# Semaphore waits guarding reuse of the block-inverse buffers by the gate tiles on the scalar engine

A Trainium2 kernel in raw Bass, reviewed for correctness before it was run.

## The reference

~~~python
import math
import jax, jax.numpy as jnp
from jax import lax
import numpy as np
D_MODEL = 1024
BATCH = 1
SEQ = 512
DEPTH = 1
DEC_BATCH = 8
DEC_SEQ = 1
PAST_LEN = 4096
PAGE_SIZE = 128
A_WIDTH = D_MODEL
A_GROUPS = 8
A_GROUP_DIM = A_WIDTH // A_GROUPS
A_CHUNK = 128
B_DK = 128
B_DV = 128
B_HEADS = D_MODEL // B_DV
B_QK = B_HEADS * B_DK
B_V = B_HEADS * B_DV
C_QKV = 2 * B_QK + B_V
B_CONV = 4
B_CHUNK = 64
N_MEM = 256
M_HEADS = 4
M_HEAD_DIM = D_MODEL // M_HEADS
M_Q = M_HEADS * M_HEAD_DIM
N_GROUPS = 4
EXP_PER_GROUP = 8
N_EXPERTS = N_GROUPS * EXP_PER_GROUP
TOP_K = 2
D_EXPERT = 512
EPS = 1e-6
PROJ_SIZES = (A_WIDTH, A_WIDTH, C_QKV, B_V, B_HEADS, B_HEADS, M_Q, 3 * D_MODEL)
PROJ_WIDTH = 2 * A_WIDTH + C_QKV + B_V + 2 * B_HEADS + M_Q + 3 * D_MODEL
kernel_name = 'hybrid_gmlp_gdn_memxattn_hiermoe_step'
F32 = jnp.float32
def split_cols(t, sizes):
    out, start = [], 0
    for s in sizes:
        out.append(t[..., start:start + s])
        start += s
    return out
def rmsnorm(x, g):
    xf = x.astype(F32)
    y = xf * lax.rsqrt(jnp.mean(xf * xf, axis=-1, keepdims=True) + EPS) * g.astype(F32)
    return y.astype(x.dtype)
def l2norm(t):
    tf = t.astype(F32)
    return tf * lax.rsqrt(jnp.sum(tf * tf, axis=-1, keepdims=True) + EPS)
def chunk_spatial_gate(u, v, w_s, b_s):
    bsz, L, _ = v.shape
    pad = (-L) % A_CHUNK
    n = (L + pad) // A_CHUNK
    vc = jnp.pad(v, ((0, 0), (0, pad), (0, 0))).reshape(bsz, n, A_CHUNK, A_GROUPS, A_GROUP_DIM)
    causal = jnp.tril(jnp.ones((A_CHUNK, A_CHUNK), bool))
    ws = jnp.where(causal, w_s, 0.0).astype(v.dtype)
    sv = jnp.einsum('gij,bnjgc->bnigc', ws, vc) + b_s.T.astype(v.dtype)[None, None, :, :, None]
    sv = sv.reshape(bsz, n * A_CHUNK, A_WIDTH)[:, :L]
    return u * sv
def gated_delta_rule(q, k, v, g, beta, s0):
    bsz, L, H, _ = q.shape
    dv = v.shape[-1]
    C = math.gcd(B_CHUNK, L)
    n = L // C
    def chunks(t):
        return t.reshape(bsz, n, C, H, -1).transpose(1, 0, 3, 2, 4)
    def chunks_h(t):
        return t.reshape(bsz, n, C, H).transpose(1, 0, 3, 2)
    qc, kc, vc = chunks(q), chunks(k), chunks(v)
    gc, bc = chunks_h(g), chunks_h(beta)
    G = jnp.cumsum(gc, axis=-1)
    incl = jnp.tril(jnp.ones((C, C), bool))
    strict = jnp.tril(jnp.ones((C, C), bool), -1)
    decay = jnp.where(incl, jnp.exp(jnp.where(incl, G[..., :, None] - G[..., None, :], 0.0)), 0.0)
    kb = kc * bc[..., None]
    m = jnp.where(strict, jnp.einsum('nbhik,nbhjk->nbhij', kb, kc) * decay, 0.0)
    rhs = jnp.concatenate([vc * bc[..., None], kb * jnp.exp(G)[..., None]], axis=-1)
    sol = lax.linalg.triangular_solve(m + jnp.eye(C, dtype=m.dtype), rhs,
                                      left_side=True, lower=True, unit_diagonal=True)
    vt, wk = sol[..., :dv], sol[..., dv:]
    attn = jnp.einsum('nbhik,nbhjk->nbhij', qc, kc) * decay
    qg = qc * jnp.exp(G)[..., None]
    kd = kc * jnp.exp(G[..., -1:] - G)[..., None]
    gl = jnp.exp(G[..., -1])
    def step(S, xs):
        vt_i, wk_i, attn_i, qg_i, kd_i, gl_i = xs
        u = vt_i - jnp.einsum('bhck,bhkv->bhcv', wk_i, S)
        o = jnp.einsum('bhck,bhkv->bhcv', qg_i, S) + jnp.einsum('bhij,bhjv->bhiv', attn_i, u)
        S = S * gl_i[..., None, None] + jnp.einsum('bhck,bhcv->bhkv', kd_i, u)
        return S, o
    s_new, o = lax.scan(step, s0, (vt, wk, attn, qg, kd, gl))
    o = o.transpose(1, 0, 3, 2, 4).reshape(bsz, L, H, dv)
    return o, s_new
def memory_kv(mem, norm_mem, w_mem_kv):
    bsz = mem.shape[0]
    kv = rmsnorm(mem, norm_mem) @ w_mem_kv
    mk, mv = split_cols(kv, (M_Q, M_Q))
    return (mk.reshape(bsz, N_MEM, M_HEADS, M_HEAD_DIM), mv.reshape(bsz, N_MEM, M_HEADS, M_HEAD_DIM))
def memory_attend(q_m, mem_k, mem_v):
    bsz, L, _ = q_m.shape
    q = q_m.reshape(bsz, L, M_HEADS, M_HEAD_DIM)
    s = jnp.einsum('blhd,bmhd->bhlm', q, mem_k.astype(q.dtype)).astype(F32) * (M_HEAD_DIM ** -0.5)
    pr = jax.nn.softmax(s, axis=-1).astype(q.dtype)
    o = jnp.einsum('bhlm,bmhd->blhd', pr, mem_v.astype(q.dtype))
    return o.reshape(bsz, L, M_Q)
def hier_moe(h, p):
    bsz, L, D = h.shape
    t = h.reshape(-1, D)
    grp_logits = (t @ p['w_router_group'] + p['b_router_group']).astype(F32)
    grp_prob = jax.nn.softmax(grp_logits, axis=-1)
    g_idx = jnp.argmax(grp_logits, axis=-1)
    p_g = jnp.take_along_axis(grp_prob, g_idx[:, None], axis=-1)
    exp_logits = (t @ p['w_router_expert'] + p['b_router_expert']).astype(F32)
    exp_logits = exp_logits.reshape(-1, N_GROUPS, EXP_PER_GROUP)
    in_grp = jnp.take_along_axis(exp_logits, g_idx[:, None, None], axis=1)[:, 0]
    top_v, top_i = lax.top_k(in_grp, TOP_K)
    w_top = jax.nn.softmax(top_v, axis=-1) * p_g
    w_exp = jnp.sum(jax.nn.one_hot(top_i, EXP_PER_GROUP, dtype=F32) * w_top[..., None], axis=1)
    combine = (jax.nn.one_hot(g_idx, N_GROUPS, dtype=F32)[:, :, None] * w_exp[:, None, :]).astype(h.dtype)
    y = jnp.zeros_like(t)
    for gi in range(N_GROUPS):
        gate = jnp.einsum('td,edf->tef', t, p['w_exp_gate'][gi])
        up = jnp.einsum('td,edf->tef', t, p['w_exp_up'][gi])
        act = jax.nn.silu(gate) * up * combine[:, gi, :, None]
        y = y + jnp.einsum('tef,efd->td', act, p['w_exp_down'][gi])
    return y.reshape(bsz, L, D)
def hybrid_layer(x, mem_k, mem_v, s0, conv_buf, p):
    bsz, L, _ = x.shape
    h = rmsnorm(x, p['norm_mix'])
    proj = h @ p['w_in']
    a_u, a_v, qkv_pre, z, beta_l, alpha_l, q_m, gate_l = split_cols(proj, PROJ_SIZES)
    a_u = jax.nn.gelu(a_u)
    a_v = rmsnorm(jax.nn.gelu(a_v), p['norm_a_v'])
    o_a = chunk_spatial_gate(a_u, a_v, p['w_s'], p['b_s'])
    ext = jnp.concatenate([conv_buf.astype(qkv_pre.dtype), qkv_pre], axis=1)
    conv = sum(p['w_conv'][j] * ext[:, j:j + L] for j in range(B_CONV))
    new_buf = ext[:, L:]
    qkv = jax.nn.silu(conv)
    q, k, v = split_cols(qkv, (B_QK, B_QK, B_V))
    q = l2norm(q.reshape(bsz, L, B_HEADS, B_DK)) * (B_DK ** -0.5)
    k = l2norm(k.reshape(bsz, L, B_HEADS, B_DK))
    v = v.reshape(bsz, L, B_HEADS, B_DV).astype(F32)
    beta = jax.nn.sigmoid(beta_l.astype(F32))
    g = -jnp.exp(p['a_log'].astype(F32)) * jax.nn.softplus(alpha_l.astype(F32) + p['dt_bias'].astype(F32))
    o_b, s_new = gated_delta_rule(q, k, v, g, beta, s0.astype(F32))
    o_b = rmsnorm(o_b.astype(x.dtype), p['norm_gdn_out']) * jax.nn.silu(z.reshape(bsz, L, B_HEADS, B_DV))
    o_b = o_b.reshape(bsz, L, B_V)
    o_c = memory_attend(q_m, mem_k, mem_v)
    gates = jax.nn.sigmoid((gate_l + p['b_gate']).astype(F32)).astype(x.dtype)
    g_a, g_b, g_c = split_cols(gates, (D_MODEL, D_MODEL, D_MODEL))
    x = x + (g_a * o_a + g_b * o_b + g_c * o_c) @ p['w_o']
    x = x + hier_moe(rmsnorm(x, p['norm_ffn']), p)
    return x, s_new.astype(s0.dtype), new_buf, a_v
def setup_inputs(seed: int = 0) -> dict:
    key = jax.random.key(seed)
    ks = jax.random.split(key, 32)
    def nrm(k, shape, scale=1.0):
        return jax.random.normal(k, shape, F32) * scale
    def gain(k, shape):
        return 1.0 + 0.1 * jax.random.normal(k, shape, F32)
    dt = jnp.exp(jax.random.uniform(ks[10], (DEPTH, B_HEADS), F32, math.log(1e-3), math.log(1e-1)))
    return {
        'x_prompt': nrm(ks[0], (BATCH, SEQ, D_MODEL)),
        'x_sample': nrm(ks[1], (DEC_BATCH, DEC_SEQ, D_MODEL)),
        'mem_prompt': nrm(ks[2], (BATCH, N_MEM, D_MODEL)),
        'cache_mem_k': nrm(ks[3], (DEPTH, DEC_BATCH, N_MEM, M_HEADS, M_HEAD_DIM)),
        'cache_mem_v': nrm(ks[4], (DEPTH, DEC_BATCH, N_MEM, M_HEADS, M_HEAD_DIM)),
        'state_gdn': nrm(ks[5], (DEPTH, DEC_BATCH, B_HEADS, B_DK, B_DV), 0.3),
        'state_conv': nrm(ks[6], (DEPTH, DEC_BATCH, B_CONV - 1, C_QKV)),
        'norm_mix': gain(ks[7], (DEPTH, D_MODEL)),
        'w_in': nrm(ks[8], (DEPTH, D_MODEL, PROJ_WIDTH), D_MODEL ** -0.5),
        'b_gate': nrm(ks[9], (DEPTH, 3 * D_MODEL), 0.1),
        'w_s': nrm(ks[11], (DEPTH, A_GROUPS, A_CHUNK, A_CHUNK), A_CHUNK ** -0.5),
        'b_s': nrm(ks[12], (DEPTH, A_GROUPS, A_CHUNK), 0.1),
        'norm_a_v': gain(ks[13], (DEPTH, A_WIDTH)),
        'w_conv': nrm(ks[14], (DEPTH, B_CONV, C_QKV), B_CONV ** -0.5),
        'a_log': jnp.log(jax.random.uniform(ks[15], (DEPTH, B_HEADS), F32, 1.0, 16.0)),
        'dt_bias': dt + jnp.log(-jnp.expm1(-dt)),
        'norm_gdn_out': gain(ks[16], (DEPTH, B_DV)),
        'norm_mem': gain(ks[17], (DEPTH, D_MODEL)),
        'w_mem_kv': nrm(ks[18], (DEPTH, D_MODEL, 2 * M_Q), D_MODEL ** -0.5),
        'w_o': nrm(ks[19], (DEPTH, D_MODEL, D_MODEL), D_MODEL ** -0.5),
        'norm_ffn': gain(ks[20], (DEPTH, D_MODEL)),
        'w_router_group': nrm(ks[21], (DEPTH, D_MODEL, N_GROUPS), D_MODEL ** -0.5),
        'b_router_group': nrm(ks[22], (DEPTH, N_GROUPS), 0.01),
        'w_router_expert': nrm(ks[23], (DEPTH, D_MODEL, N_EXPERTS), D_MODEL ** -0.5),
        'b_router_expert': nrm(ks[24], (DEPTH, N_EXPERTS), 0.01),
        'w_exp_gate': nrm(ks[25], (DEPTH, N_GROUPS, EXP_PER_GROUP, D_MODEL, D_EXPERT), D_MODEL ** -0.5),
        'w_exp_up': nrm(ks[26], (DEPTH, N_GROUPS, EXP_PER_GROUP, D_MODEL, D_EXPERT), D_MODEL ** -0.5),
        'w_exp_down': nrm(ks[27], (DEPTH, N_GROUPS, EXP_PER_GROUP, D_EXPERT, D_MODEL), D_EXPERT ** -0.5),
        'norm_final': gain(ks[28], (D_MODEL,)),
    }
def reference(x_prompt, x_sample, mem_prompt, cache_mem_k, cache_mem_v, state_gdn, state_conv,
              norm_mix, w_in, b_gate, w_s, b_s, norm_a_v, w_conv, a_log, dt_bias, norm_gdn_out,
              norm_mem, w_mem_kv, w_o, norm_ffn, w_router_group, b_router_group, w_router_expert,
              b_router_expert, w_exp_gate, w_exp_up, w_exp_down, norm_final):
    bp = x_prompt.shape[0]
    y_p, y_s = x_prompt, x_sample
    mk_list, mv_list, sp_list, cp_list, ss_list, cs_list, vs_list = [], [], [], [], [], [], []
    for l in range(DEPTH):
        p = dict(norm_mix=norm_mix[l], w_in=w_in[l], b_gate=b_gate[l], w_s=w_s[l], b_s=b_s[l],
                 norm_a_v=norm_a_v[l], w_conv=w_conv[l], a_log=a_log[l], dt_bias=dt_bias[l],
                 norm_gdn_out=norm_gdn_out[l], w_o=w_o[l], norm_ffn=norm_ffn[l],
                 w_router_group=w_router_group[l], b_router_group=b_router_group[l],
                 w_router_expert=w_router_expert[l], b_router_expert=b_router_expert[l],
                 w_exp_gate=w_exp_gate[l], w_exp_up=w_exp_up[l], w_exp_down=w_exp_down[l])
        mk_p, mv_p = memory_kv(mem_prompt, norm_mem[l], w_mem_kv[l])
        s0_p = jnp.zeros((bp, B_HEADS, B_DK, B_DV), x_prompt.dtype)
        buf_p = jnp.zeros((bp, B_CONV - 1, C_QKV), x_prompt.dtype)
        y_p, s_p, c_p, _ = hybrid_layer(y_p, mk_p, mv_p, s0_p, buf_p, p)
        y_s, s_s, c_s, v_s = hybrid_layer(y_s, cache_mem_k[l], cache_mem_v[l], state_gdn[l], state_conv[l], p)
        mk_list.append(mk_p)
        mv_list.append(mv_p)
        sp_list.append(s_p)
        cp_list.append(c_p)
        ss_list.append(s_s)
        cs_list.append(c_s)
        vs_list.append(v_s)
    y_prompt = rmsnorm(y_p, norm_final)
    y_sample = rmsnorm(y_s, norm_final)
    return (y_prompt, y_sample, jnp.stack(mk_list), jnp.stack(mv_list), jnp.stack(sp_list),
            jnp.stack(cp_list), jnp.stack(ss_list), jnp.stack(cs_list), jnp.stack(vs_list))
_drawn_inputs = setup_inputs
def setup_inputs(seed=0):
    import zlib
    import numpy as np
    out = dict(_drawn_inputs(seed))
    spreads = {}
    factors = {'b_router_expert': 4.237}
    for name, (base, spread) in spreads.items():
        noise = np.random.default_rng([zlib.crc32(name.encode()), seed]).standard_normal(out[name].shape)
        drawn = base * np.exp(spread * noise) if base else spread * noise
        out[name] = __import__('jax').numpy.asarray(drawn.astype(out[name].dtype))
    for name, factor in factors.items():
        out[name] = (out[name] * factor).astype(out[name].dtype)
    return out
~~~

## The kernel before

This version deadlocked:

~~~text
DeadlockException: Deadlock detected!
simulate(): machine quiescent with 17 timeline(s) still parked — deadlock:
  core 0 I-10000: parked on DeviceAcquire { device: Engine { engine: Pool, component: WAIT_STAGE }, role: OTHER, parts: DeviceParts { mask: 65535, mode: 0 } }
  core 0 I-10002: parked on DeviceAcquire { device: Engine { engine: Pool, component: WAIT_STAGE }, role: OTHER, parts: DeviceParts { mask: 65535, mode: 0 } }
  core 0 I-10004: parked on DeviceAcquire { device: Engine { engine: Pool, component: WAIT_STAGE }, role: OTHER, parts: DeviceParts { mask: 65535, mode: 0 } }
  core 0 I-10005: parked on DeviceAcquire { device: Engine { engine: Pool, component: WAIT_STAGE }, role: OTHER, parts: DeviceParts { mask: 65535, mode: 0 } }
  core 0 I-10007: parked on DeviceAcquire { device: Engine { engine: Pool, component: WAIT_STAGE }, role: OTHER, parts: DeviceParts { mask: 65535, mode: 0 } }
  core 0 I-10972: parked on SemWait { wait: SyncWait { sync_type: semaphore, id: 108, ant_name: Some("w_hi_ready"), wait_mode: sem_ge_imm, wait_value: Some(45), wait_reg: None }, receive_overhead_ns: 7 }
  core 0 I-10974: parked on DeviceAcquire { device: Engine { engine: DVE, component: WAIT_STAGE }, role: OTHER, parts: DeviceParts { mask: 65535, mode: 0 } }
  core 0 I-459: parked on SemWait { wait: SyncWait { sync_type: semaphore, id: 175, ant_name: Some("t_zero"), wait_mode: sem_ge_imm, wait_value: Some(5), wait_reg: None }, receive_overhead_ns: 0 }
[cut]
~~~

Parts that the change does not touch are left out, as marked.

~~~python
from contextlib import ExitStack
import numpy as np
import concourse.bass as bass
from concourse import mybir
F32 = mybir.dt.float32
F32R = mybir.dt.float32r
BF16 = mybir.dt.bfloat16
I32 = mybir.dt.int32
ALU = mybir.AluOpType
ACT = mybir.ActivationFunctionType
AX = mybir.AxisListType
D = 1024
SEQ = 512
NS = 8
T = SEQ + NS
HALF = T // 2
KD = D // 128
NM = 256
NH = 8
MH = 4
CH = 128
NCH = SEQ // CH
BLK = 256
NG, EPG = 4, 8
NE = NG * EPG
DE = 512
CAP = 64
TT, NT = 104, 5
EPS = 1e-6
NPAIR = NE // 2
SC = 2 * KD
BLOCKS = [("av", 4), ("au", 4), ("qm", 4), ("mk", 4), ("mv", 4), ("ga", 4), ("gc", 4), ("qkv", 12),
          ("gb", 4), ("z", 4), ("wo", 4)]
BLOCK_KIND = [name for name, n in BLOCKS for _ in range(n)]
FIRST_BLOCK = {name: BLOCK_KIND.index(name) for name, _ in BLOCKS}
NBLK = len(BLOCK_KIND)
WO_BLOCK = FIRST_BLOCK["wo"]
WO_TILE = 2 * WO_BLOCK
QKV_TILE = 2 * FIRST_BLOCK["qkv"]
CONST = {}
# ... lines 41 to 46 left out
NCONST = _at
PARAM = {}
# ... lines 49 to 54 left out
NPARAM = _at
# ... lines 56 to 80 left out
K_, Q_, V_ = 0, NH, 2 * NH
SLOT = [NH + h for h in range(NH)] + list(range(NH)) + [2 * NH + h for h in range(NH)]
RING3 = 2 * FIRST_BLOCK["mv"]
GB_TILE = 2 * FIRST_BLOCK["gb"]
# ... lines 85 to 91 left out
PARTS = [0, 1, 2, 3, "b0", 4, 5, 6, 7, "b1"]
NPART = len(PARTS)
BIAS_ROWS, WS_STEPS = 65, 11
# ... lines 95 to 191 left out
SCHEDULE = make_schedule()
SESSION = ("s_score", "s_value", "r_mm")
CHAIN = ("ks", "qs", "tr", "ss", "au", "mt4", "tx4", "mt5", "tk", "tx5", "ot", "turn_v")
EARLY = ("x_sumsq", "m_sumsq", "a_sumsq", "a_turn", "a_mix")
ON_THREE = EARLY + ("s_score", "s_cols", "s_value", "s_back", "l2", "l2_s", "r_mm", "f_norm")
ON_TWO = ("ba", "ba_turn", "cumsum", "p_score", "p_turn", "p_value", "rows", "sd_bcast", "sd_outer")
EITHER = ("kk", "kq", "s_norm", "sd_state", "sd_cols", "sd_ktok", "sd_utok") + CHAIN
def key(ev):
    return (ev[0],) if ev[0] in SESSION else ev
UNIT, FREE_FROM, MM_FROM = {}, {}, {}
# ... lines 202 to 217 left out
PAIRS = [_e for _e in SCHEDULE if _e[0] in ("kk", "kq")]
def pair_at(ev):
    return PAIRS.index(ev) + 1
ROWS_ZEROED = 16 * 11
EU_EXTRA = 32
SOLVED, SOLVE_SPLIT = 62, 15
TOK_UNIT = (0, 1, 3, 0, 1)
def build_step(nc, a, o):
    ctx = ExitStack()
    with ctx:
        def sem(name):
            return ctx.enter_context(nc.semaphore(name))
# ... lines 230 to 415 left out
        y_rows = nc.dram_tensor("y_rows", (2 * T, D), F32).ap()
        m_rows = nc.dram_tensor("m_rows", (NCH * NH, 128, 128), F32).ap()
        inv_rows = nc.dram_tensor("inv_rows", (2, 128, 32, 32), F32).ap()
        pp = [ctx.enter_context(nc.psum_tensor(f"pp{i}", [128, 2, 512], F32)) for i in range(4)]
# ... lines 420 to 453 left out
        mt_stored = sem("mt_stored")
        a32_loaded, inv_done, inv_stored = (sem(n) for n in ("a32_loaded", "inv_done", "inv_stored"))
        t_zero, t_loaded = sem("t_zero"), sem("t_loaded")
        up_loaded, up_from = mem_loaded, 16
        turn_stored, turn_from = ws_loaded, 32
        m_loaded = [sem(f"m_loaded{i}") for i in range(2)]
        zeroed, st_zeroed = sem("zeroed"), sem("st_zeroed")
# ... lines 461 to 523 left out
        def _(sp):
# ... lines 525 to 596 left out
            def load_inverse(c):
                sp.wait_ge(t_zero, 2 * c + (1 if c else 2))
                for i, dst in ((1, t_up[c % 2]), (0, t_lo)) if c else ((0, t_lo), (1, t_up[0])):
                    if c and i == 0:
                        sp.wait_ge(t_zero, 2 * c + 2)
                    if not c and i == 1:
                        sp.wait_ge(turn_stored, turn_from + 16)
                    for b in range(4):
                        blk = slice(32 * b, 32 * b + 32)
# ... lines 606 to 623 left out
            for ev in SCHEDULE:
# ... lines 625 to 689 left out
                elif e == "inv_store":
                    sp.wait_ge(inv_done, SOLVED)
                    sp.dma_start(inv_rows[0], inv[:]).then_inc(inv_stored, 16)
                    load_chunk_rows(0)
                    sp.wait_ge(inv_done, SOLVED + 1)
                    sp.dma_start(inv_rows[1], inv_t[:]).then_inc(turn_stored, 16)
                elif e == "t_load":
                    if ev[1] == 0:
                        sp.wait_ge(inv_stored, 16)
                    load_inverse(ev[1])
                elif e == "m_load" and ev[1]:
# ... lines 701 to 1213 left out
                                  start=True, stop=True)
                    last.then_inc(side_mm, 1)
                elif e == "rows":
                    side = begin(ev)
                    pe.wait_ge(rows_split, ev[1] + 1)
                    pe.wait_ge(mask_ready, 4)
                    mm(side[0:96, 1, 0:128], row_p[:, ev[1], :, :].rearrange("p a n -> p (a n)"), ident_b[:],
                       start=True, stop=True).then_inc(side_mm, 1)
                elif e in ("kk", "kq"):
                    pair_mm(ev)
                elif e == "l2_s":
                    side = begin(ev)
                    pe.wait_ge(s_sq_ready, 1)
                    mm(side[:, 0, 0:2 * NH * NS], const("ones"), s_sq[:].rearrange("p h b -> p (h b)"),
                       start=True, stop=True).then_inc(side_mm, 1)
                elif e == "sd_bcast":
                    side = begin(ev)
                    pe.wait_ge(sd_rhs, 3)
                    mm(side[:, 0, 0:2 * NS * NH], const("ones", NS), s_rhs[:].rearrange("b a c h -> b (a c h)"),
                       start=True, stop=True)
                    mm(side[:, 1, 0:NS * NH], const("ones"), s_qk[:].rearrange("p h b -> p (h b)"),
                       start=True, stop=True).then_inc(side_mm, 1)
                elif e == "sd_state":
                    side = begin(ev)
                    pe.wait_ge(sd_rhs, 1)
                    for i in range(2):
                        for hh in range(4):
                            h = 4 * ev[1] + hh
                            if i == 0:
                                pe.wait_ge(ring_loaded[hh], 64 + 16 * (ev[1] + 1))
                            last = mm(side[32 * hh:32 * hh + 32, i, :],
                                      s_kq2[:, h].rearrange("p r b a -> p (r b a)"),
                                      s0_ring[hh][:, 4 * i:4 * i + 4, :], start=True, stop=True, skip_group_check=True)
                    last.then_inc(side_mm, 1)
                elif e == "sd_cols":
                    side = begin(ev)
                    freed(pe, ("sd_state", ev[1]))
                    for b in range(NS):
                        last = nc.tensor.transpose(side[:, b // 4, (b % 4) * 128:(b % 4 + 1) * 128],
                                                   sd_raw[:, b * 128:(b + 1) * 128], const("ident"))
                    last.then_inc(side_mm, 1)
                elif e in ("sd_ktok", "sd_utok"):
                    side = begin(ev)
                    if e == "sd_utok":
                        pe.wait_ge(sd_u, 1)
                    for h in range(NH):
                        src = s_u[:, h, :] if e == "sd_utok" else s_kq[:, h, :, 0]
                        last = nc.tensor.transpose(side[0:NS, h // 4, (h % 4) * 128:(h % 4 + 1) * 128], src,
                                                   const("ident"))
                    last.then_inc(side_mm, 1)
                elif e == "s_norm":
                    side = begin(ev)
                    pe.wait_ge(sd_o, 1)
                    mm(side[:, 0, 0:NH * NS], const("ones"), s_tmp[:].rearrange("p h b -> p (h b)"),
                       start=True, stop=True).then_inc(side_mm, 1)
                elif e == "sd_outer":
                    h = ev[1]
                    side = begin(ev)
                    pe.wait_ge(sd_lo, 2)
                    pe.wait_ge(sd_diag[h % 2], h // 2 + 1)
                    for i in range(2):
                        last = mm(side[:, i, :], k_st[:, h, :], u_diag[h % 2][:, 4 * i:4 * i + 4, :],
                                  start=True, stop=True)
                    last.then_inc(side_mm, 1)
                elif e == "r_mm":
                    k = ev[1]
                    if k == 0:
                        side_r = begin(key(ev))
                        pe.wait_ge(small_lo, 2)
                    pe.wait_ge(x1_ready, k + 1)
                    for t in range(NT):
                        last = mm(side_r[0:TT, 0, t * (NG + NE):(t + 1) * (NG + NE)], x1[:, k, t * TT:(t + 1) * TT],
                                  w_r[:, k, :], start=(k == 0 and t == 0), stop=True, skip_group_check=True)
                    if k == KD - 1:
                        last.then_inc(router_mm, 1)
                elif e == "f_norm":
                    for k in (0, KD - 1):
                        if k == 0:
                            pe.wait_ge(f_summed, KD - 2)
                        else:
                            pe.wait_ge(sq_ready, 16 + KD)
                        for t in range(NT):
                            last = mm(pp[3][0:TT, 0, 192 + t:193 + t], x_res[:, k, t * TT:(t + 1) * TT],
                                      const("ones")[:, 0:1], start=False, stop=True, skip_group_check=True)
                    last.then_inc(side_mm, 1)
                elif e == "turn_x":
                    n = ev[1]
                    part = PARTS[n]
                    if n:
                        pe.wait_ge(xp_rest, n)
                    for u in range(4):
                        if part in ("b0", "b1"):
                            src = x1[:, u + 4 * (part == "b1"), 4 * TT:NT * TT]
                        else:
                            src = x1[:, part, u * TT:(u + 1) * TT]
                        last = nc.tensor.transpose(part_bank[:, u, :], src, const("ident"))
                    last.then_inc(xp_turned, 1)
                elif e == "rank":
                    freed(pe, ("sd_outer", NH - 1))
                    pe.wait_ge(hit_ready, 1)
                    for t in range(NT):
                        for s in range(t + 1):
                            left = strict_b[:] if s == t else ones_b[:, 0:TT]
                            mm(pp[2][0:TT, 0, t * NE:(t + 1) * NE], left, hit[:, s, :],
                               start=(s == 0), stop=(s == t))
                    for s in range(NT):
                        last = mm(pp[2][:, 0, 160:160 + NE], ones_b[:], hit[:, s, :],
                                  start=(s == 0), stop=(s == NT - 1))
                    last.then_inc(rank_mm, 1)
                elif e == "moe":
                    pe.wait_ge(rounds_set, 1)
                    rounds = pe.value_load(n_rounds[0:1, 0:1], min_val=1, max_val=9)
                    pe.wait_ge(xp_low, NPART)
                    with pe.Fori(0, rounds) as r:
                        gather(r * NPAIR, range(KD))
                        experts(r * NPAIR, first_of=r)
                        experts(r * NPAIR + 1)
                        with pe.Fori(1, NPAIR // 2 - 1) as p:
                            for j in range(2):
                                experts((r * (NPAIR // 2) + p) * 2 + j)
                        experts(r * NPAIR + (NPAIR - 2))
                        experts(r * NPAIR + (NPAIR - 1), last_of=r)
                elif e == "final":
                    def last_rows(t):
                        if t == 0:
                            pe.wait_ge(y_act, rounds * NPAIR + 1)
                        for hf in range(2):
                            if t == 0 and hf:
                                pe.wait_ge(y_dve, rounds * NPAIR + 1)
                            last = mm(pp[TOK_UNIT[t]][0:TT, hf, :], oh_t[:, t * TT:(t + 1) * TT],
                                      y_sb[1][:, hf * 512:(hf + 1) * 512], start=False, stop=True, skip_group_check=True)
                        last.then_inc(last_mm, 1)
                    def turn_out(t):
                        if t == 1:
                            pe.wait_ge(tok_sum, 3)
                        elif t > 1:
                            pe.wait_ge(fin_done, t - 1)
                        pe.wait_ge(tok_scaled, t + 1)
                        for k in range(KD):
                            last = nc.tensor.transpose(pp[2 + t % 2][:, k // 4, (k % 4) * TT:(k % 4 + 1) * TT],
                                                       yt[:, t, 1, k * 128:(k + 1) * 128], const("ident", TT)[:, 0:TT])
                        last.then_inc(out_turned, 1)
                    own(2)
                    for t in range(3):
                        last_rows(t)
                    pe.wait_ge(tok_sum, 1)
                    own(3)
                    turn_out(0)
                    last_rows(3)
                    pe.wait_ge(tok_sum, 2)
                    own(4)
                    turn_out(1)
                    last_rows(4)
                    for t in range(2, NT):
                        turn_out(t)
        @block.scalar
        def _(act):
            fn = nc.scalar.activation
            chain = [0]
            def link(ins):
                chain[0] += 1
                ins.then_inc(act_chain, 1)
                act.wait_ge(act_chain, chain[0])
            def split_hi(b):
                act.wait_ge(raw_loaded[b % 3], 16 * (b // 3 + 1))
                if b >= 2:
                    act.wait_ge(tile_mm, 2 * (b - 1))
                fn(w_h[b % 2][:], raw[b % 3][:], ACT.Copy).then_inc(hi_ready, 1)
            def squares(dst, src, done):
                for k in range(KD):
                    fn(dst[:, k, :], src[:, k, :], ACT.Square).then_inc(done, 1)
            def root_mean(ps, n, w):
                dst = rstd[:, 0:w].rearrange("p (a n) -> p a n", a=2)
                link(fn(dst, ps[:, :, 0:w // 2], ACT.Ln, bias=const("eps"), scale=1.0 / n))
                return fn(rstd[:, 0:w], rstd[:, 0:w], ACT.Exp, scale=-0.5)
            def exp_table():
                nc.scalar.preload_act_table_set("natural_log_exp_and_others")
            def tile(j, part, parts):
                what, t = kind(j)
                b = j // 2
                if j % 2 == 0 and part == 0 and 1 < b + 1 < NBLK:
                    split_hi(b + 1)
                if part < parts - 1:
                    return
                ps = pp[tile_unit(j)][:, :, 0:HALF]
                free = psum_free[tile_unit(j)]
                def whole(x):
                    return x.rearrange("p (a n) -> p a n", a=2)
                if what in ("av", "au"):
                    act.wait_ge(tile_mm, j + 1)
                    dst = av if what == "av" else au
                    fn(whole(dst[:, t, :]), ps, ACT.Gelu_apprx_tanh).then_inc(free, 1)
                elif what in ("ga", "gc"):
                    act.wait_ge(tile_mm, j + 1)
                    fn(ps, ps, ACT.Sigmoid, bias=param("b_gate", t + (16 if what == "gc" else 0)))\
                        .then_inc(tile_act, 1)
                elif what == "gb":
                    act.wait_ge(tile_mm, j + 1)
                    mmed(act, ("sd_state", 1))
                    if t >= 5:
                        act.wait_ge(inv_stored, 32)
                    fn(whole(zg[:, t, :]), ps, ACT.Sigmoid, bias=param("b_gate", t + 8)).then_inc(free, 1)
                elif what == "z":
                    act.wait_ge(tile_mm, j + 1)
                    fn(ps, ps, ACT.Silu).then_inc(tile_act, 1)
                elif what == "qkv":
                    act.wait_ge(tile_mm, j + 1)
                    act.wait_ge(conv_zero, 1)
                    if t == 0:
                        act.wait_ge(gc_added, 8)
                    if t >= 2:
                        act.wait_ge(conv_sum, t - 1)
                        act.wait_ge(ext_ready, t - 1)
                    fn(whole(xpad[t % 2][:, 3:3 + T]), ps, ACT.Copy).then_inc(conv_copy, 1)
                    if t >= 2:
                        act.wait_ge(conv_silu, t - 1)
                    fn(whole(cacc[t % 2][:, :]), ps, ACT.Copy, scale=param("w_conv", 4 * SLOT[t] + 3)).then_inc(free, 1)
                    if t >= 1:
                        silu_of(t - 1)
            def silu_of(t):
                act.wait_ge(conv_sum, t + 1)
                fn(qkv[:, SLOT[t], 0:SEQ], cacc[t % 2][:, 0:SEQ], ACT.Silu).then_inc(conv_silu, 1)
            def decay(ev):
                n = ev[1]
                c, hh = n // 2, n % 2
                if ev[0] == "kk":
                    act.wait_ge(rows_exp, 1)
                    if c:
                        act.wait_ge(mt_stored, 32 * c)
                elif c:
                    mmed(act, ("au", c - 1))
                else:
                    act.wait_ge(mt_stored, 32 * NCH)
                act.wait_ge(e_mm, pair_at(ev))
                dst = stage if ev[0] == "kk" else a_t
                for u in range(4):
                    h = 4 * hh + u
                    last = fn(dst[:, h, :], bank(ev, 1)[:, u, :], ACT.Exp, bias=col_g[:, c, h:h + 1])
                last.then_inc(e_exp, 1)
            def x_middle(n):
                act.wait_ge(xp_rest, n + 1)
                fn(part_of(1, n), x_rest[n % 2][:], ACT.Copy).then_inc(xp_mid, 1)
            def halves(ev):
                for hh in range(2):
                    mmed(act, ev, hh)
                    yield bank(ev, hh), hh, slice(4 * hh, 4 * hh + 4)
            for ev in SCHEDULE:
                e = ev[0]
                if e == "tile":
                    tile(*ev[1:])
                elif e == "x_sumsq":
                    exp_table()
                    for k in range(KD):
                        if k % 4 == 0:
                            act.wait_ge(x_loaded[k // 4], 16)
                        fn(x_sq[:, k, :], x_in[:, k, :], ACT.Square).then_inc(sq_ready, 1)
                    split_hi(0)
                    split_hi(1)
                    act.wait_ge(const_in, 32)
                    mmed(act, ev)
                    root_mean(pp[3], D, T).then_inc(side_free[3], 1)
                    for k in range(KD):
                        act.wait_ge(h_norm, k + 1)
                        fn(ht_h[:, k, :], x_in[:, k, :], ACT.Copy).then_inc(h_hi, 1)
                elif e == "m_sumsq":
                    act.wait_ge(mem_loaded, 16)
                    squares(mem_sq, mem, sq_ready)
                    exp_table()
                    mmed(act, ev)
                    root_mean(pp[3], D, NM).then_inc(side_free[3], 1)
                    for k in range(KD):
                        act.wait_ge(h_norm, 8 + k + 1)
                        fn(mem_h[:, k, :], mem[:, k, :], ACT.Copy).then_inc(h_hi, 1)
                elif e == "a_sumsq":
                    exp_table()
                    mmed(act, ev)
                    root_mean(pp[3], D, T).then_inc(side_free[3], 1)
                elif e == "a_turn":
                    mmed(act, ev)
                    fn(av_tok[:, ev[1], :].rearrange("p (a n) -> p a n", a=2), pp[3][:], ACT.Copy)\
                        .then_inc(side_free[3], 1)
                elif e == "ba":
                    act.wait_ge(small_loaded, 16)
                    fn(w_ba_h[:], w_ba[:], ACT.Copy).then_inc(small_hi, 1)
                    mmed(act, ev)
                    fn(ba_t[:].rearrange("p (a n) -> p a n", a=2), pp[2][0:16, :, 0:HALF], ACT.Copy)\
                        .then_inc(side_free[2], 1)
                elif e == "ba_turn":
                    link(fn(neg_a[:], param("a_log"), ACT.Exp))
                    act.wait_ge(g_step, 1)
                    for rows, ts in ((128, slice(0, 4)), (NS, slice(4, 5))):
                        x, y = tmp_g[0:rows, 0, ts, :], tmp_g[0:rows, 1, ts, :]
                        link(fn(y, x, ACT.Abs))
                        link(fn(y, y, ACT.Exp, scale=-1.0))
                        fn(y, y, ACT.Ln, bias=1.0).then_inc(g_act, 1)
                    y = ln_beta[:, 1]
                    link(fn(y, ba[:, 0:NCH, 0:NH], ACT.Abs))
                    link(fn(y, y, ACT.Exp, scale=-1.0))
                    fn(y, y, ACT.Ln, bias=1.0).then_inc(g_act, 1)
                    for rows, ts in ((128, slice(0, 4)), (NS, slice(4, 5))):
                        fn(beta[0:rows, ts, :], ba[0:rows, ts, 0:NH], ACT.Sigmoid).then_inc(g_act, 1)
                elif e == "cumsum":
                    act.wait_ge(g_step, 6)
                    fn(dec_end[:].rearrange("p c h -> p (c h)"), pp[2][:, 0, 32:64], ACT.Exp).then_inc(side_free[2], 1)
                    fn(s_eg[:], gate_g[0:NS, 4, :], ACT.Exp).then_inc(g_act, 1)
                elif e == "s_soft":
                    act.wait_ge(soft_max_s, 1)
                    fn(s_pr[:], pp[3][:, 0, 0:NM], ACT.Exp, bias=s_small[:, 1:2], scale=1.0 / 16,
                       accum_out=s_small[:, 2:3]).then_inc(soft_exp_s, 1)
                elif e == "p_score":
                    h = ev[1]
                    act.wait_ge(soft_max, h + 1)
                    act.wait_ge(out_av_y, 16)
                    sp_ = pp[2][:].rearrange("p a (c m) -> p (a c) m", c=2)
                    for c in range(NCH):
                        fn(prob[:, c, :], sp_[:, c, :], ACT.Exp, bias=small[:, 1, c:c + 1], scale=1.0 / 16,
                           accum_out=small[:, 2, c:c + 1]).then_inc(soft_exp, 1)
                elif e == "p_turn":
                    mmed(act, ev)
                    fn(prob_t[:], pp[2][:], ACT.Copy).then_inc(side_free[2], 1)
                elif e == "ln":
                    w = ev[1]
                    freed(act, ("l2", NH * (w + 1) - 1))
                    exp_table()
                    if w == 0:
                        fn(ln_n[:, :, NH:], ln_n[:, :, NH:], ACT.Ln, bias=const("eps")).then_inc(ln_step, 1)
                        act.wait_ge(ln_step, 2)
                        fn(e_row[:, 0], row_g[:, 0], ACT.Exp)
                        fn(e_kd[:], kd_g[:], ACT.Exp).then_inc(rows_exp, 1)
                    else:
                        fn(ln_n[:, :, 0:NH], ln_n[:, :, 0:NH], ACT.Ln, bias=const("eps_q"), scale=128.0)\
                            .then_inc(ln_step, 1)
                        act.wait_ge(ln_step, 4)
                        fn(e_row[:, 1], row_g[:, 1], ACT.Exp).then_inc(rows_exp, 1)
                elif e in ("kk", "kq"):
                    if ev[1] % 2 == 0:
                        exp_table()
                    decay(ev)
                elif e == "conv_s":
                    if ev[1]:
                        silu_of(23)
                    own = (slice(0, 2 * NH), slice(2 * NH, 3 * NH))[ev[1]]
                    act.wait_ge(convs_sum, ev[1] + 1)
                    fn(qkv[:, own, SEQ:T], cvs_sum[:, own], ACT.Silu).then_inc(convs_silu, 1)
                    if ev[1] == 0:
                        act.wait_ge(convs_silu, 1)
                        fn(s_sq[:], qkv[:, own, SEQ:T], ACT.Square).then_inc(s_sq_ready, 1)
                elif e == "l2_s":
                    mmed(act, ev)
                    link(fn(s_rn[:].rearrange("p h b -> p (h b)"), pp[3][:, 0, 0:2 * NH * NS], ACT.Ln, bias=const("eps")))
                    fn(s_rn[:, 0:NH], s_rn[:, 0:NH], ACT.Exp, scale=-0.5, bias=const("q_scale_all"))
                    fn(s_rn[:, NH:], s_rn[:, NH:], ACT.Exp, scale=-0.5).then_inc(side_free[3], 1)
                elif e == "turn_v":
                    c = ev[1]
                    for out, hh, hs in halves(ev):
                        for u in range(4):
                            h = 4 * hh + u
                            last = fn(qkv[:, 2 * NH + h, c * CH:(c + 1) * CH], out[:, u, :], ACT.Copy,
                                      scale=beta[:, c, h:h + 1])
                        last.then_inc(side_free[UNIT[ev]], 1)
                elif e == "tr":
                    c = ev[1]
                    for out, hh, hs in halves(ev):
                        fn(qkv[:, 2 * NH + 4 * hh:2 * NH + 4 * hh + 4, c * CH:(c + 1) * CH], out, ACT.Copy)\
                            .then_inc(side_free[UNIT[ev]], 1)
                elif e == "qs":
                    c = ev[1]
                    act.wait_ge(rows_exp, 2)
                    for out, hh, hs in halves(ev):
                        for u in range(4):
                            h = 4 * hh + u
                            last = fn(qkv[:, h, c * CH:(c + 1) * CH], out[:, u, :], ACT.Copy, scale=e_row[:, 1, c, h:h + 1])
                        last.then_inc(side_free[UNIT[ev]], 1)
                elif e == "mt5":
                    for out, hh, hs in halves(ev):
                        fn(t_lo[64:128, hs, 0:64], out[64:128, :, 0:64], ACT.Copy).then_inc(side_free[UNIT[ev]], 1)
                elif e == "tk":
                    n = ev[1]
                    for out, hh, hs in halves(ev):
                        for u in range(4):
                            h = 4 * hh + u
                            last = fn(m_t[n % 2][:, h, :], out[:, u, :], ACT.Copy, scale=e_kd[:, n, h:h + 1])
                        last.then_inc(side_free[UNIT[ev]], 1)
                elif e == "sq":
                    c = ev[1]
                    cs = slice(c * CH, (c + 1) * CH)
                    for hh in range(2):
                        freed(act, ("au", c), hh)
                        for u in range(4):
                            h = 4 * hh + u
                            last = fn(qkv[:, NH + h, cs], qkv[:, h, cs], ACT.Square, accum_out=o_sum[:, c, h:h + 1])
                        link(last)
                    if c == NCH - 1:
                        exp_table()
                    link(fn(o_rstd[:, c, :], o_sum[:, c, :], ACT.Ln, bias=const("eps"), scale=1.0 / 128))
                    fn(o_rstd[:, c, :], o_rstd[:, c, :], ACT.Exp, scale=-0.5).then_inc(o_normed, 1)
                elif e == "s_norm":
                    mmed(act, ev)
                    link(fn(s_sq[:, 0:NH, :].rearrange("p h b -> p (h b)"), bank(ev, 0).rearrange("p u n -> p (u n)")
                            [:, 0:NH * NS], ACT.Ln, bias=const("eps"), scale=1.0 / 128))
                    fn(s_sq[:, 0:NH, :], s_sq[:, 0:NH, :], ACT.Exp, scale=-0.5).then_inc(side_free[UNIT[ev]], 1)
# ... lines 1615 to 2448 left out
def kernel(**inputs):
# ... lines 2450 to 2496 left out
    a = {k: nc.dram_tensor(f"in_{k}", v.shape, mybir.dt.from_np(v.dtype), kind="ExternalInput").ap()
         for k, v in arrays.items()}
    o = {k: nc.dram_tensor(f"out_{k}", (128, n), F32, kind="ExternalOutput").ap() for k, n in outs.items()}
# ... lines 2500 to 2514 left out
~~~

## The change

The two stores of the solved block inverses, `inv` and `inv_t`, now report on separate semaphores so that the first can be reloaded before the second has finished. The scalar engine's late `gb` tiles write `zg` slots 5 to 7 over storage that the second store reads from (`inv_t`), so these writes must come after that store. The change replaces the single wait for two increments on `inv_stored` with one wait on each semaphore, using the `turn_from` base for the shared one.

~~~diff
--- before.py
+++ after.py
@@ -1410,9 +1410,10 @@
                 elif what == "gb":
                     act.wait_ge(tile_mm, j + 1)
                     mmed(act, ("sd_state", 1))
                     if t >= 5:
-                        act.wait_ge(inv_stored, 32)
+                        act.wait_ge(inv_stored, 16)
+                        act.wait_ge(turn_stored, turn_from + 16)
                     fn(whole(zg[:, t, :]), ps, ACT.Sigmoid, bias=param("b_gate", t + 8)).then_inc(free, 1)
                 elif what == "z":
                     act.wait_ge(tile_mm, j + 1)
                     fn(ps, ps, ACT.Silu).then_inc(tile_act, 1)
~~~

## The check

The check is the build for the chip, then a run in the instruction-level simulator with its race detector on. The run must end, and the outputs must be finite and agree with the reference within bounds. The ways it can end:

A. it passes
B. a data race: two accesses to the same memory (SBUF, PSUM or DRAM) that nothing orders, a PSUM bank conflict among them
C. a semaphore race: a wait that different increments can meet, or an increment or clear that is not ordered with a wait and can change what the wait sees
D. deadlock or hang: instructions wait on each other for ever, whether the build finds the cycle, the simulator stops, or the run times out
E. NaN or inf turns up in an output or on the way
F. wrong values: finite, but they differ from the reference by more than the check allows
G. a read of memory that was never written or still holds another tile's data, or an access out of bounds
H. the build refuses the kernel: no space, an operand or instruction that the hardware rules do not allow, or a check of the builder such as low-precision accumulation
I. the chip stops the program with an error

## The review, before the run

**The old deadlock.** `inv_store` issues two stores: `inv_rows[0]` with `.then_inc(inv_stored, 16)` and `inv_rows[1]` with `.then_inc(turn_stored, 16)`. In the code shown, `inv_stored` therefore tops out at 16. The old `act.wait_ge(inv_stored, 32)` could not be met.

The dump agrees. Block `gb` starts at 40, so t = 5 is tile 85, in block 42. By then ScalarE has issued `split_hi(0)` to `split_hi(43)`, which is 44 increments. The parked DVE instruction wants `w_hi_ready` at 45, and `split_hi(44)` belongs to tile 86. ScalarE stopped at tile 85 explains that wait exactly.

**Are the new waits reachable?** `inv_stored` reaches 16 from the first store. `turn_stored` is `ws_loaded` with base 32, so the second wait is for 48: two earlier loads plus the second store.

SP makes the same two waits: `sp.wait_ge(inv_stored, 16)` at `t_load` 0, and `sp.wait_ge(turn_stored, turn_from + 16)` inside `load_inverse(0)`. In the dump SP is parked on `t_zero >= 5`, which is `2 * c + 1` for c = 2. SP runs in order, so it had already passed both waits while ScalarE had not yet got past tile 85. Both new waits were true in that state, so this edit adds no cycle through `load_chunk_rows(0)` or the solver.

The hazard is a write of `zg[:, t, :]` for t >= 5 over bytes the second store reads. The aliasing itself is in omitted lines. The first store waits for `inv_done` at `SOLVED`, the second for `SOLVED + 1`, and each increments on completion. Waiting on both completions orders the ScalarE write behind both DMA reads, and transitively behind the solver's writes. The Trainium skill's DMA page says a transfer's data is settled only at the full 16; both thresholds ask for complete multiples.

**Shared semaphore.** If the two ws loads contribute 32 and the store 16, then 48 needs all three, and no subset meets it. An early wait for 32 could in principle be met by one load plus the store. The store, however, follows the whole solve, long after the `a_mix` stage that presumably uses those weights. SP's wait for 48 already used this aliasing and ran without a reported race before the deadlock. A hidden further increment of `ws_loaded` would weaken this, but none is visible.

**Reload path.** Reads of `inv_rows[0]` and `inv_rows[1]` for later chunks follow SP's own chunk-0 waits in program order. The `t_zero` thresholds are 2 for c = 0, and 2c+1 then 2c+2 afterwards. They are unchanged.

**Remaining ScalarE tile work.** The PSUM release is still `.then_inc(free, 1)`, once per tile. `mmed(act, ("sd_state", 1))` and `tile_mm` at `j + 1` are untouched. For t = 6 and 7 the two waits repeat on monotone semaphores and pass at once.

**Numerics, shapes, build.** No operand, dtype, shape or table changes. Two waits in place of one allocate no new semaphore.

**Least trusted place.** The omitted DVE and Pool code deserves the least trust. Another user of the `inv` storage may still wait for `inv_stored` at 32, or may wait for 16 where it needs the second store as well. The first would deadlock again and the second would race. The dump is cut, so the Pool head's wait is not visible. Chains 2 and 3, `z`, `wo` and the expert stage also run past the old stopping point for the first time since the stores were split. The visible parked waits are explained by the ScalarE stall: DVE directly, and SP's `t_zero` plausibly downstream.

A 0.67, B 0.08, C 0.05, D 0.12, E 0.01, F 0.04, G 0.02, H 0.005, I 0.005

Forecast: A

## The result

The version passed the check.

## Why

**The only edit, and what it removes.** In the code shown, `inv_stored` gets one increment of 16, from the store to `inv_rows[0]`. The store to `inv_rows[1]` reports with `.then_inc(turn_stored, 16)`. So `act.wait_ge(inv_stored, 32)` asked for a count that no visible line supplies. The version before deadlocked; the version after differs only in this wait, and it passed. That pair decides that the wait was the cause and that no second cycle lay behind it.

**Where ScalarE stopped.** The dump's printed lines do not show ScalarE's own wait, so this is inferred. The blocks before `gb` sum to 40, so `gb` starts at tile 80, and t = 5 is tile 85 if `kind`, left out, numbers tiles in order. `x_sumsq` issues `split_hi(0)` and `split_hi(1)`, and each even tile from 2 to 84 issues `split_hi(b + 1)`. After tile 84 that makes 44 increments. The parked wait on `w_hi_ready` for 45 fits the one due at tile 86, taking `hi_ready` to be that semaphore.

**The new waits can be met.** In SP's code, `inv_store` issues both stores, with `load_chunk_rows(0)` between them. After them `load_inverse(0)` needs `sp.wait_ge(turn_stored, turn_from + 16)`, and `t_load` 0 needs `sp.wait_ge(inv_stored, 16)`. The dump has an instruction parked on `t_zero` at 5, which is `2 * c + 1` for c = 2. The only `t_zero` waits shown are SP's, in `load_inverse`. If chunks load in rising order, SP had already passed both waits while ScalarE was stuck. Neither store then depends on ScalarE getting past that tile.

**The accesses are ordered.** The stores read `inv` and `inv_t`, after `inv_done` reaches `SOLVED` and `SOLVED + 1`. The comparison by t suggests that `zg` from t = 5 overlies that storage; the layout is left out. From t = 5 ScalarE writes `zg[:, t, :]` only after both waits, which stand for both stores having completed, so none of those writes meets a store's read. For t = 6 and 7 the counts already stand, provided nothing clears them.

**The shared semaphore.** `turn_stored` is `ws_loaded` with base 32, so the wait is for 48. If the earlier loads give 32 and nothing else adds to it by then, 48 needs all of them and the whole second store; no part of them can reach it.

**Slips that could have broken it (not run).**
- Keeping only `inv_stored` at 16 would leave the second store free to be reading still, a race if those bytes overlap `inv_t` and nothing else orders the two.
- Waiting for `turn_stored` at 16 could be met by the earlier loads and would not order the second store.
- Waiting for `turn_from + 32` would hang as the old 32 did, if no line left out adds another 16.

**What is not settled.** Which `zg` slots lie over which buffer is not shown, so whether both waits are needed is open. The pass shows that together they are enough in the simulated run.

## On a chip

No run on a chip is shown. The Trainium skill's page on DMA says that a completion count can climb before all data has landed and that two transfers sharing a semaphore can meet a threshold early. The wait for 48 relies there on the earlier loads' 32 and this store's 16 being all that `ws_loaded` receives by then, which rests on lines left out.

## The review in hindsight

The forecast was right. Two steps decided it: counting the increments of `inv_stored` against 32, and using the dump as evidence for the new waits: "SP runs in order, so it had already passed both waits while ScalarE had not yet got past tile 85." That turned the question of whether 48 can be reached into a state the machine had been in.

That step was put more firmly than the print allows. The dump does not name the engine of the instruction parked on `t_zero`, and the order of the `t_load` events lies in the schedule, which is left out. Likewise "ScalarE stopped at tile 85 explains that wait exactly" rests on `kind` and on `hi_ready` being `w_hi_ready`. Both readings fit everything shown, and the pass supports them.

The place it trusted least, another user of the same storage that still waits for the old count or for too little, was a fair suspicion. The run closed the deadlock half of it, and the race detector reported nothing for the other.

## What to carry to other kernels

When a store's completion moves from one semaphore to another, list every wait on the old semaphore and recount what it can still reach; a threshold left at the old total hangs if nothing else supplies the missing count. Replace such a wait with one wait per semaphore, each at a full multiple of 16, adding the base where a semaphore is shared, and check what else can add to that semaphore before the wait. A deadlock dump also shows what was already reached: an in-order engine parked further on has passed the waits before it in its own stream, and that is evidence, before any run, on whether a proposed wait for the same counts can be met.
